# A change to a kernel

A Trainium2 kernel in Tile for eight cores. Each change is traced through the code before it is run; then its result is given, and at the end why.

## The inputs

From the reference program:

~~~python
D_MODEL = 1024
BATCH = 1
SEQ = 2048
DEPTH = 1
CHUNK = 64
N_HEADS_TOTAL = 16
HEAD_DIM = D_MODEL // N_HEADS_TOTAL
N_HEADS_A = 4
LEFT_CHUNKS = 8
BAND = (LEFT_CHUNKS + 1) * CHUNK
MAX_REL = 128
N_HEADS_B = 4
Q_BLOCK = 128
N_HEADS_C = 8
DECAY_LORA = D_MODEL // 16
AAA_LORA = D_MODEL // 16
GATE_LORA = D_MODEL // 8
WIDTH_A = N_HEADS_A * HEAD_DIM
WIDTH_B = N_HEADS_B * HEAD_DIM
WIDTH_C = N_HEADS_C * HEAD_DIM
MIX_WIDTH = WIDTH_A + WIDTH_B + WIDTH_C
COLS_A = 3 * WIDTH_A
COLS_B = 3 * WIDTH_B + N_HEADS_B
COLS_C = 3 * WIDTH_C + DECAY_LORA + AAA_LORA + GATE_LORA
IN_COLS = COLS_A + COLS_B + COLS_C
C_SPLITS = [int(s) for s in np.cumsum([WIDTH_C, WIDTH_C, WIDTH_C, DECAY_LORA, AAA_LORA])]
D_FF = ((8 * D_MODEL // 3 + 127) // 128) * 128
CONV_W = 3
RMS_EPS = 1e-6
LNX_EPS = 64e-5
NEG_INF = -1e30
kernel_name = "hybrid_chunked_fox_rwkv7_convglu"
_drawn_inputs = setup_float32
def setup_float32(seed: int = 0) -> dict:
    key = jax.random.key(0)
    ks = iter(jax.random.split(key, 32))
    nrm = lambda shape, s: jax.random.normal(next(ks), shape, jnp.float32) * s
    L = DEPTH
    return {
        "x": jax.random.normal(next(ks), (BATCH, SEQ, D_MODEL), jnp.float32),
        "mix_norm_g": 1.0 + nrm((L, D_MODEL), 0.02),
        "w_in": nrm((L, D_MODEL, IN_COLS), D_MODEL ** -0.5),
        "q_norm_a": 1.0 + nrm((L, HEAD_DIM), 0.02),
        "k_norm_a": 1.0 + nrm((L, HEAD_DIM), 0.02),
        "rel_bias": nrm((L, N_HEADS_A, 2 * MAX_REL + 1), 0.5),
        "q_norm_b": 1.0 + nrm((L, HEAD_DIM), 0.02),
        "k_norm_b": 1.0 + nrm((L, HEAD_DIM), 0.02),
        "forget_bias": 3.0 + nrm((L, N_HEADS_B), 0.5),
        "shift_mu": jax.random.uniform(next(ks), (L, COLS_C), jnp.float32),
        "w0": -2.0 + nrm((L, WIDTH_C), 0.5),
        "w2": nrm((L, DECAY_LORA, WIDTH_C), 0.5 * DECAY_LORA ** -0.5),
        "a0": nrm((L, WIDTH_C), 0.1),
        "a2": nrm((L, AAA_LORA, WIDTH_C), AAA_LORA ** -0.5),
        "g2": nrm((L, GATE_LORA, WIDTH_C), GATE_LORA ** -0.5),
        "k_k": 0.85 + nrm((L, N_HEADS_C, HEAD_DIM), 0.05),
        "k_a": 1.0 + nrm((L, N_HEADS_C, HEAD_DIM), 0.05),
        "r_k": nrm((L, N_HEADS_C, HEAD_DIM), 0.1),
        "lnx_g": 1.0 + nrm((L, WIDTH_C), 0.02),
        "lnx_b": nrm((L, WIDTH_C), 0.02),
        "w_out": nrm((L, MIX_WIDTH, D_MODEL), MIX_WIDTH ** -0.5),
        "ffn_norm_g": 1.0 + nrm((L, D_MODEL), 0.02),
        "w_up": nrm((L, D_MODEL, 2 * D_FF), D_MODEL ** -0.5),
        "conv_w": nrm((L, CONV_W, D_FF), CONV_W ** -0.5),
        "conv_b": nrm((L, D_FF), 0.02),
        "w_down": nrm((L, D_FF, D_MODEL), D_FF ** -0.5),
    }
def setup_float32(seed=0):
    import zlib
    import numpy as np
    out = dict(_drawn_inputs(seed))
    spreads = {}
    factors = {'mix_norm_g': 3.333,
     'q_norm_a': 8.0,
     'k_norm_a': 8.0,
     'rel_bias': 3.243,
     'q_norm_b': 8.0,
     'k_norm_b': 8.0,
     'w2': 2.832,
     'a0': 3.545,
     'k_k': 7.831,
     'lnx_g': 8.0,
     'lnx_b': 7.6,
     'ffn_norm_g': 3.843,
     'conv_b': 5.876}
    for name, (base, spread) in spreads.items():
        noise = np.random.default_rng([zlib.crc32(name.encode()), seed]).standard_normal(out[name].shape)
        drawn = base * np.exp(spread * noise) if base else spread * noise
        out[name] = __import__('jax').numpy.asarray(drawn.astype(out[name].dtype))
    for name, factor in factors.items():
        out[name] = (out[name] * factor).astype(out[name].dtype)
    return out
def setup_inputs():
    return {k: jnp.asarray(v).astype(jnp.bfloat16) for k, v in setup_float32(0).items()}
~~~

## The kernel

This version passes the check below. Parts that the changes do not touch are left out, as marked.

~~~python
from concourse import mybir
import concourse.bass as bass
from concourse.masks import make_identity
AF = mybir.ActivationFunctionType
OP = mybir.AluOpType
AX = mybir.AxisListType
bf = mybir.dt.bfloat16
f32 = mybir.dt.float32
NEG = -1e30
GROUPS = [list(range(8))]
EIGHT = ("core_a", "core_b", "hbm")
FOUR = ("core_a", "core_b")
def input_shard_spec():
    return {
        "rel_bias": (None, FOUR, None),
        "forget_bias": (None, FOUR),
        "w0": (None, EIGHT),
        "w2": (None, None, EIGHT),
        "a0": (None, EIGHT),
        "a2": (None, None, EIGHT),
        "g2": (None, None, EIGHT),
        "k_k": (None, EIGHT, None),
# ... lines 23 to 27 left out
def kernel(tc, ins, outs):
    nc = tc.nc
    T = 2048
    DC = 1024
# ... lines 32 to 34 left out
    def mm(out, l, r, start=True, stop=True):
        nc.tensor.matmul(out, l, r, start=start, stop=stop)
# ... lines 37 to 43 left out
    ps = est.enter_context(tc.psum_pool(name="ps", bufs=1))
    dr = est.enter_context(tc.tile_pool(name="dr", bufs=1, space=bass.MemoryType.DRAM))
    ACT = mybir.EngineType.Activation
    NOSYNC = mybir.DependencyInfo(mybir.DependencyClass.NoSync, mybir.DependencyReason.DATA)
    turn = [0]
    TAGB = {"r": 3, "s": 3, "o": 2}
    def pst(tag=None, dt=f32):
        if tag is None:
            tag = "rsorsors"[turn[0] % 8]
            turn[0] += 1
        return ps.tile([128, 512 if dt == f32 else 1024], dt, tag=tag, name="pst" + tag, bufs=TAGB[tag])
    def at(off, shape, dt, name, bufs=1):
        return big.tile(shape, dt, name=name, tag=name, offset=off, bufs=bufs)
    NF = 22
    FF = 2816
# ... lines 59 to 70 left out
    rr = at(R2 + 16384, [128, 1025], bf, "rr")
    wv = w_in.rearrange("(k p) c -> p k c", p=128)
    vrows = cst.tile([11, 128], bf, name="vrows")
    vrows2 = cst.tile([96, 128], bf, name="vrows2")
    grow = cst.tile([8, 128], bf, name="grow")
    lo, hi = slice(0, 64), slice(64, 128)
    def wload(eng, W, dst, width, src):
        eng.dma_start(out=W[:, :, dst:dst + width], in_=wv[:, :, src])
    def xload(h):
        for kt in range(8):
            nc.sync.dma_start(out=xT[:, kt, 16 + 1024 * h:16 + 1024 * h + 1024],
                              in_=x_d[1024 * h:1024 * h + 1024, 128 * kt:128 * kt + 128], transpose=True)
    CB = 1540
    v2 = lambda src: src.unsqueeze(0)
    SP = mybir.EngineType.SP
# ... lines 86 to 97 left out
    DVE = mybir.EngineType.DVE
    PE = mybir.EngineType.PE
    POOL = mybir.EngineType.Pool
# ... lines 101 to 112 left out
    ident = cst.tile([128, 128], bf, name="ident")
# ... lines 114 to 121 left out
    w2s = cst.tile([128, 64], bf, name="w2s")
    gd(out=w2s[0:64, :], in_=ins["w2"][0])
    gd(out=w2s[64:128, :], in_=ins["a2"][0])
    omr = cst.tile([128, 64], bf, name="omr")
    fb = cst.tile([128, 1], bf, name="fb")
    fbf = cst.tile([128, 1], f32, name="fbf")
    rows = cst.tile([128, 3, 64], bf, name="rows")
    g2s = cst.tile([128, 64], bf, name="g2s")
    tabr = at(RD + 12416, [1, 768], bf, "tabr")
    ext = dr.tile([1, 768], bf, name="ext")
    lev = {}
    def level_masks(ns):
      for n in ns:
          m = cst.tile([128, 128], bf, name=f"lev{n}")
          h = n // 2
          nc.gpsimd.memset(m[:], 0.0)
          v = m[:].rearrange("p (a b) -> p a b", b=n)
          nc.gpsimd.memset(v[:, :, 0:h], 1.0)
          nc.gpsimd.affine_select(out=v, in_=v, compare_op=OP.is_ge, fill=0.0, base=-h, pattern=[[-n, 128 // n], [0, n]], channel_multiplier=1)
          nc.gpsimd.affine_select(out=v, in_=v, compare_op=OP.is_ge, fill=0.0, base=n - 1, pattern=[[n, 128 // n], [0, n]], channel_multiplier=-1)
          nc.gpsimd.tensor_tensor(m[:], m[:], ident[:], op=OP.add)
          lev[n] = m
    nc.vector.memset(xT[:, :, 0:16], 0.0)
    ones = cst.tile([128, 128], bf, name="ones")
    nc.vector.memset(ones[:], 1.0)
    onef = cst.tile([128, 128], f32, name="onef")
    nc.vector.memset(onef[:], 1.0)
    epsb = cst.tile([128, 4], f32, name="epsb")
    nc.vector.memset(epsb[:, 0:1], 64e-5)
    nc.vector.memset(epsb[:, 1:2], 1e-6)
    blk = cst.tile([128, 128], bf, name="blk")
# ... lines 153 to 155 left out
    vf = cst.tile([128, 115], f32, name="vf")
    vo = cst.tile([128, 16], f32, name="vo")
    rkv = cst.tile([128, 2], bf, name="rkv")
    nc.vector.memset(rkv[:], 0.0)
    def fold(W, act=False):
        for kt in range(8):
            if act:
                nc.scalar.activation(W[:, kt, :], W[:, kt, :], AF.Copy, scale=vf[:, kt:kt + 1])
            else:
                nc.vector.tensor_scalar(W[:, kt, :], W[:, kt, :], vf[:, kt:kt + 1], None, op0=OP.mult)
    rTs = [cst.tile([128, 4], f32, name=f"rT{i}") for i in range(4)]
# ... lines 167 to 176 left out
    XO, PO, DO = RX + 22592, RX + 26688, RX + 29760
    vt = at(RX + 30592, [128, 16, 64], bf, "vt")
    rs = at(RX + 32640, [128, 1024], bf, "rs")
    ks = at(RX + 34688, [128, 1024], bf, "ks")
    rk = at(RX + 36736, [128, 1024], bf, "rk")
    was = at(RD + 14336, [128, T], bf, "was")
    fz = cst.tile([128, 16], f32, name="fz")
    xres = cst.tile([128, 8, 258], bf, name="xres")
    def proj(out, W, c0, rhs_of):
        for kt in range(8):
            mm(out, W[:, kt, c0:c0 + 128], rhs_of(kt), start=(kt == 0), stop=(kt == 7))
    def shift(dst, src, mcol, n0, n1):
        nc.vector.tensor_scalar(dst[:, n0:n1], src[:, 1 + n0:1 + n1], vo[:, mcol - 8:mcol - 7], None, op0=OP.mult)
        nc.vector.scalar_tensor_tensor(dst[:, n0:n1], src[:, n0:n1], vf[:, mcol:mcol + 1], dst[:, n0:n1], op0=OP.mult, op1=OP.add)
    def evac_rk(tb, prk):
        c0 = 512 * tb
        rb = rinv[:, 1 + c0:513 + c0]
        hf, o = tb // 2, (tb % 2) * 512
        nc.vector.tensor_tensor(kr[64 * hf:64 * hf + 64, 1 + o:513 + o], prk[64:128, :], rb[64:128, :], op=OP.mult)
        nc.vector.tensor_tensor(rr[64 * hf:64 * hf + 64, 1 + o:513 + o], prk[0:64, :], rb[0:64, :], op=OP.mult)
        if tb == 1:
            nc.vector.tensor_copy(kr[64:128, 0:1], kr[0:64, 1024:1025])
            nc.vector.tensor_copy(rr[64:128, 0:1], rr[0:64, 1024:1025])
    def rinv_of(tb, pp):
        c0 = 512 * tb
        nc.scalar.activation(rinv[:, 1 + c0:513 + c0], pp[:], AF.Ln, scale=1.0 / 1024, bias=epsb[:, 1:2])
        nc.scalar.activation(rinv[:, 1 + c0:513 + c0], rinv[:, 1 + c0:513 + c0], AF.Exp, scale=-0.5)
    def epsm_of(tb, pp):
        nc.vector.tensor_scalar(epsm[:, 512 * tb:512 * tb + 512], pp[:], 1e-6 / 1024, 1e-12, op0=OP.mult, op1=OP.add)
    def rT_of(tb):
        c0 = 512 * tb
        pr = pst("o")
        for j in range(4):
            mm(pr[:, j:j + 1], rinv[0:1, 1 + c0 + 128 * j:129 + c0 + 128 * j], onef[0:1, 0:1], start=(j == 0), stop=(j == 3))
        nc.vector.tensor_copy(rTs[tb][:], pr[:, 0:4])
    def values(tt):
        pv = pst("s")
        for kt in range(8):
            mm(pv[:, 0:193], xT[:, kt, 16 + 128 * tt:144 + 128 * tt], Wv[:, kt, :], start=(kt == 0), stop=(kt == 7))
        sc = rTs[tt // 4][:, tt % 4:tt % 4 + 1]
        nc.scalar.activation(vt[:, tt, :], pv[:, 0:64], AF.Copy, scale=sc)
        nc.scalar.activation(vAB[:, tt, :, 0:64], pv[:, 64:192].rearrange("p (a b) -> p a b", b=64), AF.Copy, scale=sc)
        nc.scalar.activation(fz[:, tt:tt + 1], pv[:, 192:193], AF.Copy, scale=sc)
    def squares(h, dve):
        xq = at(R2, [128, 8, 1024], bf, "xq")
        for kt in range(8):
            xs = xT[:, kt, 16 + 1024 * h:1040 + 1024 * h]
            if kt in dve:
                nc.vector.tensor_tensor(xq[:, kt, :], xs, xs, op=OP.mult)
            else:
                nc.scalar.activation(xq[:, kt, :], xs, AF.Square)
        return xq
    def ss_mm(pp, xq, kt, i):
        mm(pp[:], ones[:], xq[:, kt, 512 * i:512 * i + 512], start=(kt == 0), stop=(kt == 7))
    def rk_mm(pp, kt, tb):
        mm(pp[:], Wrk[:, kt, :], xT[:, kt, 16 + 512 * tb:528 + 512 * tb], start=(kt == 0), stop=(kt == 7))
    def lora_mm():
        pw = [pst("s"), pst("s")]
        for i in range(2):
            proj(pw[i][:, 0:257], Wl, 128 * i, lambda kt: xT[:, kt, bass.ds(pid * 256 + 15, 257)])
        return pw
    def lora(pw):
        ro = rinv[:, bass.ds(pid * 256, 257)]
        for i in range(2):
            nc.vector.tensor_tensor(lown[:, i, :], pw[i][:, 0:257], ro, op=OP.mult)
            nc.vector.tensor_scalar(lsh[:, i, :], lown[:, i, 1:257], vo[:, 7 + i:8 + i], None, op0=OP.mult)
            nc.vector.scalar_tensor_tensor(lsh[:, i, :], lown[:, i, 0:256], vf[:, 15 + i:16 + i], lsh[:, i, :], op0=OP.mult, op1=OP.add)
            if i == 0:
                nc.scalar.activation(lsh[0:64, 0, :], lsh[0:64, 0, :], AF.Tanh)
            else:
                nc.scalar.activation(lsh[:, 1, :], lsh[:, 1, :], AF.Sigmoid)
    def share():
        dst = [t_[:].rearrange("p (r c) -> p r c", r=8) for t_ in (was, gls)]
        with tc.collective(replica_groups=GROUPS, shared_outs=dst, sems=2) as cc:
            n_ = [cc.remote_dma_broadcast_einops(dst[i], lsh[:, i, :], remote_sem=cc.sems[i], repeat="R p c -> S p R c") for i in range(2)]
            for i in range(2):
                cc.wait_inc(cc.sems[i], n_[i], acquire=[dst[i]])
    ld = at(RD + 18432, [128, 8, 129], f32, "ld")
    av = at(RD + 22560, [128, 8, 128], bf, "av")
    def gates(q):
        pz = pst("r")
        pa_ = pst("r")
        for hf in range(2):
            cc0 = 1024 * hf + 512 * q
            mm(pz[64 * hf:64 * hf + 64, :], w2s[0:64, :], was[0:64, cc0:cc0 + 512])
            mm(pa_[64 * hf:64 * hf + 64, :], w2s[64:128, :], was[64:128, cc0:cc0 + 512])
        nc.scalar.activation(ld[:, 4 * q:4 * q + 4, 1:129], pz[:].rearrange("p (a b) -> p a b", b=128), AF.Sigmoid, bias=vf[:, 10:11])
        nc.scalar.activation(av[:, 4 * q:4 * q + 4, :], pa_[:].rearrange("p (a b) -> p a b", b=128), AF.Sigmoid, bias=vf[:, 11:12])
    def norm_sq(pp):
        sq = at(R2 + 36864, [128, 512], bf, "sq", bufs=2)
        nc.scalar.activation(sq[:], pp[:], AF.Square)
        return sq
    def norm_mm(sq, eps_ap, tag):
        p2 = pst(tag)
        mm(p2[:], blk[:], sq[:], start=True, stop=False)
        if len(eps_ap.shape) == 4:
            eps_ap = eps_ap.rearrange("p i o t -> p i (o t)")
            mm(p2[:].rearrange("p (i t) -> p i t", t=128), blk[:], eps_ap, start=False, stop=True)
        else:
            mm(p2[:], blk[:], eps_ap, start=False, stop=True)
        return p2
    def norm_fa(p2):
        fa = at(R2 + 32768, [128, 512], f32, "fa", bufs=2)
        nc.scalar.activation(fa[:], p2[:], AF.Ln, scale=1.0 / 64)
        nc.scalar.activation(fa[:], fa[:], AF.Exp, scale=-0.5)
        return fa
    def norm_out(pp, fa, gcol, dstA, dstB):
        nc.vector.scalar_tensor_tensor(dstA, pp[0:64, :], vf[0:64, gcol:gcol + 1], fa[0:64, :], op0=OP.mult, op1=OP.mult)
        nc.vector.scalar_tensor_tensor(dstB, pp[64:128, :], vf[64:128, gcol:gcol + 1], fa[64:128, :], op0=OP.mult, op1=OP.mult)
    def k_mm(tb, tag="r"):
        pk = pst(tag)
        proj(pk[:], Wk, 0, lambda kt: xT[:, kt, 16 + 512 * tb:528 + 512 * tb])
        return pk
    def k_eps(tb):
        return epsm[:, 512 * tb:512 * tb + 512]
    def q_eps(j):
        return epsm[:].rearrange("p (i two t) -> p i two t", two=2, t=128)[:, 4 * j:4 * j + 4, bass.ds(par, 1), :]
    def k_out(tb, pk, fa):
        norm_out(pk, fa, 17, kA[0:64, 512 * tb:512 * tb + 512], kB[0:64, 512 * tb:512 * tb + 512])
    def q_mm(j):
        pq = pst("s")
        own = xT[:, :, 16:16 + T].rearrange("p k (i two t) -> p k i two t", two=2, t=128)
        for kt in range(8):
            mm(pq[:].rearrange("p (i t) -> p i t", t=128), Wq[:, kt, :],
               own[:, kt, 4 * j:4 * j + 4, bass.ds(par, 1), :].rearrange("p i o t -> p i (o t)"), start=(kt == 0), stop=(kt == 7))
        return pq
    def q_out(j, pq, fa):
        norm_out(pq, fa, 18, qA[0:64, 512 * j:512 * j + 512], qB[0:64, 512 * j:512 * j + 512])
    m0 = at(RD + 24640, [128, 4, 129], f32, "m0")
    cl = at(RD + 26720, [128, 8, 129], f32, "cl")
    E5 = float(-0.6065306597126334)
    cm = cst.tile([128, 8], f32, name="cm")
    P = at(RD + 30848, [128, 8, 129], bf, "P")
    Pi = at(RD + 32928, [128, 8, 128], bf, "Pi")
    kq = at(RD + 34976, [128, 1024], bf, "kq")
    ksq = at(RD + 37024, [128, 1024], bf, "ksq")
    k2 = at(RD + 39072, [128, 1024], bf, "k2")
    AR = at(RD, [128, 8, 2, 128], bf, "AR")
    Bt = at(RD + 4096, [128, 8, 128], bf, "Bt")
    Kt = at(RD + 6144, [128, 8, 128], bf, "Kt")
    V = at(RD + 8192, [128, 16, 64], bf, "V")
    Sp = at(RD + 10240, [64, 17, 64], bf, "Sp")
    Vc = at(RX + 38784, [128, 16, 64], bf, "Vc")
    vm = cst.tile([128, 16], f32, name="vm")
    bon = cst.tile([128, 16], f32, name="bon")
    vs1 = at(R2 + 28672, [128, 16, 64], bf, "vs1")
    vs2 = at(R2 + 30720, [128, 16, 64], bf, "vs2")
    def vmix(q):
        sl = slice(8 * q, 8 * q + 8)
        nc.gpsimd.tensor_tensor(vs1[:, sl, :], vt[:, sl, :], omr[:].unsqueeze(1).to_broadcast([128, 8, 64]), op=OP.mult)
        nc.gpsimd.tensor_tensor(vs2[:, sl, :], vt[:, sl, :], rows[:, 0:1, :].to_broadcast([128, 8, 64]), op=OP.mult)
    def vshift(q):
        vq = V[:, 8 * q:8 * q + 8, :]
        sl = slice(8 * q, 8 * q + 8)
        pv = pst("s")
        sl = slice(8 * q, 8 * q + 8)
        fl = lambda t_: t_.rearrange("p a b -> p (a b)")
        mm(pv[:], ident[:], fl(vs1[:, sl, :]), start=True, stop=False)
        mm(pv[:], shm[:], fl(vs2[:, sl, :]), start=False, stop=False)
        f0 = 64 if q == 0 else 0
        mm(pv[:, f0:], shb[:], fl(vs2[:, 8 * q - (q > 0):8 * q + 7, :]), start=False, stop=True)
        nc.scalar.activation(vq, pv[:].rearrange("p (a b) -> p a b", b=64), AF.Copy)
        m_ = vm[:, 8 * q:8 * q + 8]
        nc.vector.reduce_sum(m_, vq, axis=AX.X)
        nc.vector.tensor_scalar(m_, m_, 1.0 / 64, None, op0=OP.mult)
        nc.gpsimd.tensor_tensor(Vc[:, 8 * q:8 * q + 8, :], vq, m_.unsqueeze(2).to_broadcast([128, 8, 64]), op=OP.subtract)
    v4 = lambda t_, q: t_[:, 512 * q:512 * q + 512].rearrange("p (a b) -> p a b", b=128)
    def prep_decay(q):
        cs = slice(4 * q, 4 * q + 4)
        nc.vector.tensor_tensor_scan(cl[:, cs].rearrange("p a b -> p (a b)"), m0[:].rearrange("p a b -> p (a b)"),
                                     ld[:, cs].rearrange("p a b -> p (a b)"), 0.0, op0=OP.mult, op1=OP.add)
        nc.vector.tensor_copy(cm[:, cs], cl[:, cs, 64])
        nc.vector.tensor_tensor(cl[:, cs], cl[:, cs], cm[:, cs].unsqueeze(2).to_broadcast([128, 4, 129]), op=OP.subtract)
    def decay_exp(q):
        cs = slice(4 * q, 4 * q + 4)
        nc.scalar.activation(P[:, cs], cl[:, cs], AF.Exp, scale=E5)
        nc.scalar.activation(Pi[:, cs], cl[:, cs, 1:129], AF.Exp, scale=-E5)
    def prep(q):
        cs = slice(4 * q, 4 * q + 4)
        f = slice(512 * q, 512 * q + 512)
        rn = rns[q]
        avf = av[:, cs].rearrange("p a b -> p (a b)")
        nc.gpsimd.tensor_scalar(k2[:, f], avf, vf[:, 13:14], vo[:, 5:6], op0=OP.mult, op1=OP.add)
        nc.gpsimd.tensor_tensor(k2[:, f], k2[:, f], ks[:, f], op=OP.mult)
        nc.vector.tensor_tensor(AR[:, cs, 1, :], v4(rs, q), P[:, cs, 1:129], op=OP.mult)
        nc.vector.scalar_tensor_tensor(kq[:, f], kq[:, f], float(2.0 ** 10), rn[:], op0=OP.mult, op1=OP.mult)
        nc.vector.tensor_tensor(ksq[:, f], kq[:, f], avf, op=OP.mult)
        nc.vector.tensor_tensor(Bt[:, cs], v4(ksq, q), Pi[:, cs], op=OP.mult)
        nc.vector.tensor_tensor(AR[:, cs, 0, :], v4(kq, q), P[:, cs, 0:128], op=OP.mult)
        nc.vector.tensor_tensor(Kt[:, cs], v4(k2, q), Pi[:, cs], op=OP.mult)
    def prep_late(q):
        cs = slice(4 * q, 4 * q + 4)
        f = slice(512 * q, 512 * q + 512)
        db = Dl[:, cs].unsqueeze(2).to_broadcast([128, 4, 128])
        nc.gpsimd.tensor_tensor(Bt2[:, cs], Bt[:, cs], db, op=OP.mult)
        nc.gpsimd.tensor_tensor(Kt2[:, cs], Kt[:, cs], db, op=OP.mult)
        nc.gpsimd.tensor_tensor(rk[:, f], rs[:, f], k2[:, f], op=OP.mult)
    nc.vector.memset(kA[64:128, :], -1.0)
    nc.vector.memset(kB[64:128, :], -1.0)
    pgv = pst("o", bf)
    nc.tensor.transpose(pgv[:, 0:8], grow[:], ident[0:8, 0:8])
    nc.vector.tensor_copy(vf[:, 0:8], pgv[:, 0:8])
    fold(Wrk)
    xq = squares(0, (0, 2, 4, 6, 7))
    fold(Wk)
# ... lines 382 to 384 left out
    for kt in range(8):
        for i in range(2):
            ss_mm(ss[i], xq, kt, i)
        for i in range(2):
            rk_mm(prk[i], kt, i)
    pk = [None] * 4
    rinv_of(0, ss[0])
    epsm_of(0, ss[0])
# ... lines 393 to 396 left out
    nc.tensor.transpose(pgv[:, 0:11], vrows[:], ident[0:11, 0:11])
    nc.vector.tensor_copy(vf[:, 8:19], pgv[:, 0:11])
    nc.vector.tensor_scalar(vo[:, 0:9], vf[:, 8:17], -1.0, 1.0, op0=OP.mult, op1=OP.add)
    nc.vector.tensor_scalar(vf[:, 18:19], vf[:, 18:19], 0.125, None, op0=OP.mult)
    nc.vector.tensor_copy(rkv[0:64, 0:1], vf[0:64, 14:15])
    nc.vector.tensor_copy(rkv[64:128, 1:2], vf[64:128, 14:15])
    pk[0] = k_mm(0)
    evac_rk(0, prk[0])
    rT_of(0)
    pk[1] = k_mm(1)
    evac_rk(1, prk[1])
    rT_of(1)
    fa0 = norm_mm(norm_sq(pk[0]), k_eps(0), "r")
    xq = squares(1, (0, 2, 4, 6, 7))
    values(0)
    values(1)
    fa1 = norm_mm(norm_sq(pk[1]), k_eps(1), "r")
    k_out(0, pk[0], norm_fa(fa0))
    values(2)
    k_out(1, pk[1], norm_fa(fa1))
    values(3)
    nc.gpsimd.memset(ld[:, :, 0:1], 0.0)
    nc.gpsimd.memset(vAB[:, :, :, 64:65], 1.0)
# ... lines 420 to 432 left out
    shm = cst.tile([128, 128], bf, name="shm")
    nc.gpsimd.memset(shm[:], 0.0)
    nc.gpsimd.affine_select(out=shm[:], in_=shm[:], compare_op=OP.not_equal, fill=1.0, base=-1, pattern=[[1, 128]], channel_multiplier=-1)
    shb = cst.tile([128, 128], bf, name="shb")
    nc.gpsimd.memset(shb[:], 0.0)
    nc.gpsimd.affine_select(out=shb[:, 0:1], in_=shb[:, 0:1], compare_op=OP.not_equal, fill=1.0, base=-127, pattern=[[0, 1]], channel_multiplier=1)
    lmask = cst.tile([128, 4, 128], bf, name="lmask")
# ... lines 440 to 444 left out
    m2T = cst.tile([128, 128], bf, name="m2T")
# ... lines 446 to 449 left out
    triu = cst.tile([128, 128], f32, name="triu")
    nc.gpsimd.affine_select(out=triu[:], in_=onef[:], compare_op=OP.is_ge, fill=0.0, base=0, pattern=[[1, 128]], channel_multiplier=-1)
    identf = cst.tile([128, 128], f32, name="identf")
    make_identity(nc, identf[:])
    level_masks((4, 8, 16))
    flip = cst.tile([128, 128], bf, name="flip")
    nc.gpsimd.memset(flip[:], 0.0)
    nc.gpsimd.affine_select(out=flip[:], in_=flip[:], compare_op=OP.not_equal, fill=1.0, base=-127, pattern=[[1, 128]], channel_multiplier=1)
    cwide = cst.tile([128, 384], bf, name="cwide")
    nc.gpsimd.memset(cwide[:], 0.0)
    nc.gpsimd.affine_select(out=cwide[:], in_=cwide[:], compare_op=OP.is_ge, fill=NEG, base=128, pattern=[[-1, 384]], channel_multiplier=1)
    maskB = cst.tile([128, 256], bf, name="maskB")
    nc.gpsimd.tensor_copy(maskB[:], cwide[:, bass.ds(par * (-128) + 128, 256)])
    nc.gpsimd.tensor_copy(fbf[:], fb[:])
    nc.gpsimd.tensor_scalar(omr[:], rows[:, 0, :], -1.0, 1.0, op0=OP.mult, op1=OP.add)
    nc.gpsimd.tensor_copy(tabr[:, 0:511], tabr[:, 511:512].to_broadcast([1, 511]))
    gd(out=ext[:], in_=tabr[:])
# ... lines 467 to 490 left out
    for tt in range(4, 7):
        values(tt)
    pk[2] = k_mm(2, "o")
    for q in range(2):
        f = slice(512 * q, 512 * q + 512)
        shift(ks, kr, 9, 512 * q, 512 * q + 512)
        nc.vector.tensor_scalar(kq[:, f], ks[:, f], vf[:, 12:13], None, op0=OP.mult)
        nc.vector.tensor_tensor(ksq[:, f], kq[:, f], kq[:, f], op=OP.mult)
    values(7)
    sq2 = norm_sq(pk[2])
    pk[3] = k_mm(3, "o")
    sq3 = norm_sq(pk[3])
    vmix(0)
    gates(0)
    gates(1)
    rns = []
    for q in range(2):
        pn = pst("r")
        mm(pn[:], blk[:], ksq[:, 512 * q:512 * q + 512])
        rn = at(R2 + 20480, [128, 512], f32, "rn", bufs=2)
        nc.vector.tensor_scalar(rn[:], pn[:], 1e-24, float(2.0 ** 20), op0=OP.max, op1=OP.mult)
        rns.append(rn)
    values(8)
    for n0 in (0, 512):
        shift(rs, rr, 8, n0, n0 + 512)
    values(9)
    back = nc.scalar.preload_act_table_set("natural_log_exp_and_others")
    prep_decay(0)
    prep_decay(1)
    values(10)
    values(11)
    for q in range(2):
        nc.scalar.activation(rns[q][:], rns[q][:], AF.Ln)
        nc.scalar.activation(rns[q][:], rns[q][:], AF.Exp, scale=-0.5)
        decay_exp(q)
    values(12)
    values(13)
    values(14)
    values(15)
    p2 = norm_mm(sq2, k_eps(2), "r")
    p3 = norm_mm(sq3, k_eps(3), "r")
    fk2 = norm_fa(p2)
    fk3 = norm_fa(p3)
    pq0 = q_mm(0)
    pq1 = q_mm(1)
    pool_region.close()
    Dl = cst.tile([128, 8], f32, name="Dl")
    D = cst.tile([64, 16], f32, name="D")
    Bt2 = at(RD + 22656, [128, 8, 128], bf, "Bt2")
    Kt2 = at(RD + 24704, [128, 8, 128], bf, "Kt2")
    def scales():
        nc.vector.tensor_tensor(Dl[:, 0:7], cl[:, 0:7, 128], cm[:, 1:8], op=OP.add)
        nc.vector.memset(Dl[:, 7:8], 0.0)
        cmx = cst.tile([64, 1], f32, name="cmx")
        nc.vector.tensor_copy(cmx[:], cm[64:128, 0:1])
        nc.vector.tensor_tensor(Dl[0:64, 7:8], cl[0:64, 7, 128:129], cmx[:], op=OP.add)
        nc.scalar.activation(Dl[:], Dl[:], AF.Exp, scale=E5)
        nc.vector.tensor_copy(D[:, 0:8], Dl[0:64, :])
        nc.vector.tensor_copy(D[:, 8:16], Dl[64:128, :])
    Atok = at(RD + 12416, [128, 16, 2, 64], bf, "Atok")
# ... lines 551 to 554 left out
    LM = at(R2, [128, 16, 4, 128], bf, "LM")
    TT = at(R2 + 16384, [128, 16, 128], bf, "TT")
    TN = at(R2 + 20480, [128, 16, 128], bf, "TN")
    AU = at(R2 + 24576, [128, 16, 2, 64], bf, "AU")
# ... lines 559 to 565 left out
    qof = lambda grp: (grp % 2, grp // 2)
    def tok(q, k_):
        src, dst, sgn = ((lambda c_: AR[:, c_, 0, :], Atok[:, :, 0, :], 1.0), (lambda c_: Bt2[:, c_, :], Bneg[:], -1.0),
                         (lambda c_: Kt2[:, c_, :], Ktok[:], 1.0))[k_]
        pb = pst("r", bf)
        for i in range(4):
            nc.tensor.transpose(pb[:, 128 * i:128 * i + 128], src(4 * q + i), ident[:])
        pv4 = pb[:, 0:512].rearrange("p (c h k) -> p h c k", h=2, k=64)
        for hf in range(2):
            nc.scalar.activation(dst[:, 8 * hf + 4 * q:8 * hf + 4 * q + 4], pv4[:, hf], AF.Copy, scale=sgn)
    def lm_mm(grp):
        cs = [4 * grp + i for i in range(4)]
        sl = slice(4 * grp, 4 * grp + 4)
        for j in cs:
            hs = slice(64 * (j // 8), 64 * (j // 8) + 64)
            c_ = j % 8
            pl = pst("r")
            ar = AR[hs, c_, :, :].rearrange("p a b -> p (a b)")
            mm(pl[:, 0:256], Bt[hs, c_, :], ar)
            mm(pl[:, 256:512], Kt[hs, c_, :], ar)
            lmj = LM[:, j].rearrange("p a b -> p (a b)")
            if j % 2 == 0:
                nc.vector.tensor_tensor(lmj, pl[:], lmask[:].rearrange("p a b -> p (a b)"), op=OP.mult)
            else:
                nc.scalar.activation(lmj[:, 0:256], pl[:, 0:256], AF.Copy, scale=-1.0)
                nc.scalar.activation(lmj[:, 256:512], pl[:, 256:512], AF.Copy)
                l4 = lmj.rearrange("p (a b t) -> p a b t", b=2, t=128)
                nc.gpsimd.affine_select(out=l4, in_=l4, compare_op=OP.is_ge, fill=0.0, base=-1, pattern=[[0, 2], [1, 2], [1, 128]], channel_multiplier=-1)
    def lm_fin(grp):
        cs = [4 * grp + i for i in range(4)]
        sl = slice(4 * grp, 4 * grp + 4)
        sel = nc.gpsimd.affine_select(out=LM[:, sl, 0, :], in_=LM[:, sl, 0, :], compare_op=OP.not_equal, fill=1.0, base=0, pattern=[[0, 4], [1, 128]],
                                channel_multiplier=-1)
        nc.vector.tensor_tensor(TT[:, sl], LM[:, sl, 0, :], b4(m2T), op=OP.mult)
        pb = pst("r", bf)
        for i, j in enumerate(cs):
            nc.tensor.transpose(pb[:, 128 * i:128 * i + 128], TT[:, j, :], ident[:])
        nc.scalar.activation(TN[:, sl].rearrange("p a b -> p (a b)"), pb[:, 0:512], AF.Copy)
        return sel
    def level_x(n, grp):
        px = pst("r")
        for i in range(4):
            j = 4 * grp + i
            mm(px[:, 128 * i:128 * i + 128], LM[:, j, 0, :], TN[:, j, :])
        X = at(XO, [128, 4, 128], bf, "X", bufs=4)
        nc.vector.tensor_tensor(X[:], p4(px), b4(lev[n]), op=OP.mult)
        return X
# ... lines 613 to 627 left out
    def mv(grp):
        cs = [4 * grp + i for i in range(4)]
        sl = slice(4 * grp, 4 * grp + 4)
        pm = pst("r")
        for i, j in enumerate(cs):
            mm(pm[:, 64 * i:64 * i + 64], LM[:, j, 2, :], Vc[:, j, :])
        nc.scalar.activation(Atok[:, sl, 1, :], pm[:, 0:256].rearrange("p (a b) -> p a b", b=64), AF.Copy)
    def fin1(grp):
        cs = [4 * grp + i for i in range(4)]
        sl = slice(4 * grp, 4 * grp + 4)
        pa_ = pst("r")
        for i, j in enumerate(cs):
            mm(pa_[:, 128 * i:128 * i + 128], TT[:, j, :], Atok[:, j].rearrange("p a b -> p (a b)"))
        nc.scalar.activation(AU[:, sl].rearrange("p a b c -> p a (b c)"), p4(pa_), AF.Copy)
    def fin2(grp):
        cs = [4 * grp + i for i in range(4)]
# ... lines 644 to 659 left out
    def pair(grp):
        pc = pst("r")
        for p in range(2):
            j = 4 * grp + 2 * p
            mm(pc[0:64, 64 * p:64 * p + 64], Na[:, 2 * grp + p, :], Gt[:, j + 1, :])
        for p in range(2):
            j = 4 * grp + 2 * p
            mm(pc[0:64, 128 + 64 * p:192 + 64 * p], Gt[:, j + 1, :], Hh[:, j, :])
        nc.scalar.activation(Gc[:, 2 * grp:2 * grp + 2].rearrange("p a b -> p (a b)"), pc[0:64, 0:128], AF.Copy)
        nc.vector.tensor_tensor(Hc[:, 2 * grp:2 * grp + 2], pc[0:64, 128:256].rearrange("p (a b) -> p a b", b=64),
                                Hh[:, 4 * grp:4 * grp + 4].rearrange("p (a two) b -> p a two b", two=2)[:, :, 1, :], op=OP.add)
    def fin3(grp):
        cs = [4 * grp + i for i in range(4)]
        sl = slice(4 * grp, 4 * grp + 4)
        hs = slice(64 * (grp // 2), 64 * (grp // 2) + 64)
        pr = pst("r")
        for i, j in enumerate(cs):
            mm(pr[hs, 128 * i:128 * i + 128], AU[:, j, 0, :], LM[:, j, 1, :])
        nc.vector.tensor_tensor(Rh[:, sl], pr[hs, :].rearrange("p (a b) -> p a b", b=128), AR[hs, 4 * (grp % 2):4 * (grp % 2) + 4, 1, :], op=OP.add)
    t1 = cst.tile([128, 16], f32, name="t1")
    t2 = cst.tile([128, 16], f32, name="t2")
    tot = cst.tile([128, 17], f32, name="tot")
    cr = cst.tile([16, 128], f32, name="cr")
    def forget_a():
        nc.vector.tensor_scalar(fz[:], fz[:], fbf[:, 0:1], None, op0=OP.add)
        nc.vector.tensor_scalar(t1[:], fz[:], -1.0, None, op0=OP.mult)
        nc.vector.tensor_tensor(t1[:], t1[:], fz[:], op=OP.max)
        nc.vector.tensor_scalar(t2[:], fz[:], -1.0, 0.0, op0=OP.mult, op1=OP.max)
        nc.vector.memset(tot[:, 0:1], 0.0)
        nc.scalar.activation(t1[:], t1[:], AF.Exp, scale=-1.0)
        nc.scalar.activation(t1[:], t1[:], AF.Ln, bias=onef[:, 0:1])
    def forget_b():
        nc.vector.tensor_tensor(t1[:], t1[:], t2[:], op=OP.add)
        pc = pst("o")
        mm(pc[:, 0:16], triu[:], t1[:])
        mm(pc[:, 16:32], onef[:], t1[:])
        return pc
    def forget_c(pc):
        nc.vector.tensor_tensor_scan(tot[:, 1:17], onef[:, 0:16], pc[:, 16:32], 0.0, op0=OP.mult, op1=OP.add)
        nc.vector.tensor_tensor(t2[:], pc[:, 0:16], tot[:, 0:16], op=OP.add)
        nc.tensor.transpose(pc[0:16, 128:256], t2[:], identf[:])
    def forget_d(pc):
        nc.vector.tensor_copy(cr[:], pc[0:16, 128:256])
        for i in range(3):
            ch = cst.tile([16, 128], bf, name=f"ch{i}")
            nc.vector.tensor_copy(ch[:], cr[:])
            if i < 2:
                nc.vector.tensor_tensor(cr[:], cr[:], ch[:], op=OP.subtract)
            last_row = nc.gpsimd.dma_start(out=kB[65 + i:66 + i, :].rearrange("o (a b) -> o a b", b=128), in_=ch[:])
        return last_row
    bandr = cst.tile([128, 640], bf, name="bandr")
    e0 = ext[:]
    nc.gpsimd.dma_start(out=bandr[:], in_=bass.AP(e0.tensor, e0.offset, [[1, 128], [1, 640]]))
    band = cst.tile([128, 640], bf, name="band")
    biasA = cst.tile([128, 768], bf, name="biasA")
    def bias_a():
        nc.gpsimd.memset(biasA[:], NEG)
        for c0, c1 in ((0, 512), (512, 640)):
            pf = pst("s")
            mm(pf[:, 0:c1 - c0], flip[:], bandr[:, c0:c1])
            nc.scalar.activation(band[:, c0:c1], pf[:, 0:c1 - c0], AF.Copy)
        nc.gpsimd.memset(band[0:64, 576:640], NEG)
        nc.gpsimd.memset(band[64:128, 0:64], NEG)
        nc.gpsimd.tensor_copy(biasA[:, bass.ds(par * 128, 640)], band[:])
    GG = at(RD + 26752, [128, 16, 64], bf, "GG")
    BB = at(RD + 28800, [128, 16, 64], bf, "BB")
# ... lines 726 to 729 left out
    s2 = cst.tile([128, 16], f32, name="s2")
# ... lines 731 to 735 left out
    def gate_mm(q):
        pg = pst("r")
        for i in range(8):
            j = 8 * q + i
            mm(pg[:, 64 * i:64 * i + 64], gls[:, 128 * j:128 * j + 128], g2s[:])
        nc.scalar.activation(gt[:, 8 * q:8 * q + 8, :].rearrange("p a b -> p (a b)"), pg[:], AF.Copy)
    def bonus():
        pbn = pst("r")
        for c_ in range(8):
            mm(pbn[:, 2 * c_:2 * c_ + 2], rk[:, 128 * c_:128 * c_ + 128], rkv[:])
        nc.vector.tensor_copy(bon[:].rearrange("p (h c) -> p c h", h=2), pbn[:, 0:16].rearrange("p (c h) -> p c h", h=2))
        nc.gpsimd.tensor_tensor(GG[:], gt[:], r16(1), op=OP.mult)
        nc.gpsimd.tensor_tensor(BB[:], V[:], bon[:].unsqueeze(2).to_broadcast([128, 16, 64]), op=OP.mult)
        nc.gpsimd.tensor_tensor(BB[:], BB[:], r16(2), op=OP.add)
        nc.gpsimd.tensor_tensor(BB[:], BB[:], gt[:], op=OP.mult)
# ... lines 751 to 767 left out
    def inner(q):
        pys[q] = pst("r")
        for i in range(8):
            j = 8 * q + i
            o = pys[q][:, 64 * i:64 * i + 64]
            mm(o, LM[:, j, 1, :], AU[:, j, 1, :], start=(i == 0), stop=False)
            mm(o, LM[:, j, 3, :], Vc[:, j, :], start=False, stop=False)
    def state(m):
        pS = pst("r")
        mm(pS[0:64, 0:64], Gc[:, m, :], Sp[:, 2 * m, :])
        nc.vector.tensor_tensor(Sp[:, 2 * m + 2, :], pS[0:64, 0:64], Hc[:, m, :], op=OP.add)
    def outer(q):
        pO = pst("r")
        for i in range(4):
            mm(pO[0:64, 64 * i:64 * i + 64], Gt[:, 8 * q + 2 * i, :], Sp[:, 8 * q + 2 * i, :])
        nc.vector.tensor_tensor(odd(Sp, q)[:, :, 1, :], pO[0:64, 0:256].rearrange("p (a b) -> p a b", b=64), odd(Hh, q)[:, :, 0, :], op=OP.add)
    def finish(q):
        for i in range(8):
            j = 8 * q + i
            mm(pys[q][:, 64 * i:64 * i + 64], Rh[:, j, :], Sp[:, j, :], start=False, stop=(i == 7))
        out_c(q, pys[q])
    def recurrence():
        order = (0, 2, 1, 3)
        steps = [(n, g_) for n in seq for g_ in (order if n < 128 else (0, 1, 2, 3))]
        Xn = level_x(*steps[0])
        for k_, (n, g_) in enumerate(steps):
            Xk = Xn
            if k_ + 1 < len(steps):
                Xn = level_x(*steps[k_ + 1])
            level_u(n, g_, Xk, k_ % 2 == 1)
            yield
            if 6 <= k_ < 12:
                tok((k_ - 6) // 3, (k_ - 6) % 3)
            if k_ in (12, 13):
                gate_mm(k_ - 12)
            if k_ == 14:
                bonus()
            if 15 <= k_ < 19:
                mv(order[k_ - 15])
            if n == 128:
                fin1(g_)
                if g_ > 0:
                    yield
                    fin2(g_ - 1)
                    yield
                if g_ > 1:
                    pair(g_ - 2)
            yield
        fin2(3)
        yield
        pair(2)
        state(0)
        fin3(0)
        yield
        pair(3)
        state(1)
        fin3(1)
        yield
        state(2)
        inner(0)
        yield
        state(3)
        outer(0)
        yield
        fin3(2)
        state(4)
        yield
        finish(0)
        yield
        state(5)
        fin3(3)
        yield
        inner(1)
        state(6)
        yield
        outer(1)
        yield
        finish(1)
        nc.vector.tensor_copy(sendC[:, 1:8, 0:2], sendC[:, 0:7, 256:258])
        yield
    seq = (4, 8, 16, 32, 64, 128)
    prep(0)
    lm_mm(0)
    lm_mm(2)
    prep(1)
    lm_fin(0)
    lm_mm(1)
    lm_fin(2)
    k_out(2, pk[2], fk2)
    lm_mm(3)
    steps = recurrence()
    next(steps)
    lm_fin(1)
    forget_a()
    k_out(3, pk[3], fk3)
    sq0 = norm_sq(pq0)
    next(steps)
    next(steps)
    last = lm_fin(3)
    vmix(1)
    scales()
    fpc = forget_b()
    sq1 = norm_sq(pq1)
    next(steps)
    next(steps)
    p2 = norm_mm(sq0, q_eps(0), "o")
    fa0 = norm_fa(p2)
    forget_c(fpc)
    next(steps)
    vshift(0)
    next(steps)
    q_out(0, pq0, fa0)
    rows_in = forget_d(fpc)
    p2 = norm_mm(sq1, q_eps(1), "o")
    fa1 = norm_fa(p2)
    next(steps)
    next(steps)
    q_out(1, pq1, fa1)
    vshift(1)
    next(steps)
    bias_a()
    pgv = pst("s", bf)
    nc.tensor.transpose(pgv[:, 0:96], vrows2[:], ident[0:96, 0:96])
    nc.vector.tensor_copy(vf[:, 19:115], pgv[:, 0:96])
    next(steps)
    il = contextlib.ExitStack()
    il.enter_context(tc.issue_after(last.ins))
    prep_late(0)
    prep_late(1)
# ... lines 897 to 900 left out
    wo = at(RO, [128, 8, 1024], bf, "wo")
    wod = ins["w_out"][0]
    wl = []
    wl.append(nc.sync.dma_start(out=wo[0:64, 0:4, :], in_=wod[0:256, :].rearrange("(h p) c -> p h c", p=64)))
    wl.append(nc.sync.dma_start(out=wo[64:128, 0:4, :], in_=wod[256:512, :].rearrange("(h p) c -> p h c", p=64)))
    wl.append(nc.sync.dma_start(out=wo[:, 4:8, :], in_=wod[512:1024, :].rearrange("(h p) c -> p h c", p=128)))
    wud = ins["w_up"][0].rearrange("(k p) (g c) -> p k g c", p=128, g=2)
    wu = [at(R1, [128, 8, 2, 1408], bf, "wu0")]
    for s_ in range(2):
        for g_ in range(2):
            wl.append(nc.sync.dma_start(out=wu[0][:, :, g_, 704 * s_:704 * s_ + 704], in_=wud[:, :, g_, 704 * s_:704 * s_ + 704]))
    tc.add_manual_dep(wl[0].ins, rows_in.ins.name, mybir.DependencyInfo(mybir.DependencyClass.Sync, mybir.DependencyReason.DATA), reason="small loads first")
    for a_, b_ in zip(wl[1:], wl[:-1]):
        tc.add_manual_dep(a_.ins, b_.ins.name, NOSYNC, reason="load order")
# ... lines 915 to 917 left out
    def pass1(i, q_t, k_t, blocks, m_ap, m_from):
# ... lines 919 to 922 left out
        for b_ in range(nbank):
# ... lines 924 to 928 left out
            if ms:
                mo = (4 * b_ + ms[0] - m_from) * 128
                mm(pS[:, 128 * ms[0]:w_], ident[:], m_ap[:, mo:mo + w_ - 128 * ms[0]], start=False, stop=True)
            nc.vector.reduce_max(mb[:] if nbank == 1 else mx[:, b_:b_ + 1], pS[:, 0:w_], axis=AX.X)
            if b_ == nbank - 1 and nbank > 1:
                nc.vector.reduce_max(mb[:], mx[:, 0:nbank], axis=AX.X)
            yield mb
    def max_row(i, q_t, mb):
        po = pst("o")
        mm(po[0:1, 128:256], mb[:], ident[:])
        nc.vector.tensor_copy(q_t[64:65, 128 * i:128 * i + 128], po[0:1, 128:256])
        return po
    def pass2(po, i, q_t, k_t, v_t, blocks, m_ap, m_from, ycol):
        nb = len(blocks)
        nbank = (nb + 3) // 4
        held = None
        def weigh(b_, bl, pT):
            for x_, kb in enumerate(bl):
                mm(po[:, 0:65], pT[:, 128 * x_:128 * x_ + 128], vAB[:, kb, v_t, :], start=(b_ == 0 and x_ == 0),
                   stop=(b_ == nbank - 1 and x_ == len(bl) - 1))
        for b_ in range(nbank):
# ... lines 950 to 958 left out
            pT = at(PO, [128, 512], bf, "pT", bufs=3)
            nc.scalar.activation(pT[:, 0:w_], pS[:, 0:w_], AF.Exp)
            if held:
                weigh(*held)
# ... lines 963 to 977 left out
    def attend():
        mbs, pos = {}, {}
        for t_ in range(18):
            a_ = pass1(*jobs[t_][0]) if t_ < 16 else iter(())
            c_ = pass2(pos[t_ - 2], *jobs[t_ - 2][1]) if t_ >= 2 else iter(())
            first = True
            go_a = go_c = True
            while go_a or go_c:
                r_ = next(a_, None)
                go_a = r_ is not None
                if go_a:
                    mbs[t_] = r_
                if first and 1 <= t_ < 17:
                    j_ = jobs[t_ - 1][0]
                    pos[t_ - 1] = max_row(j_[0], j_[1], mbs[t_ - 1])
                first = False
                go_c = next(c_, 0) is None
                yield
    g1, g2 = steps, attend()
    for k_ in range(60):
        next(g1, None)
        for _ in range(2 if k_ >= 40 else 1 if k_ % 3 < 2 else 0):
            next(g2, None)
    for g_ in (g1, g2):
        for _ in g_:
            pass
    pb = pst("s", bf)
    for i in range(8):
        nc.tensor.transpose(pb[:, 128 * i:128 * i + 128], yAB[:, i, :], ident[:])
    nc.vector.tensor_copy(sendAB[:, :, 2:130], pb[:].rearrange("p (a b) -> p a b", b=128))
    nc.vector.tensor_copy(sendAB[:, 1:8, 0:2], sendAB[:, 0:7, 128:130])
    region.close()
    il.close()
    act = at(RX, [128, NF, 256], bf, "act")
    x1 = at(RX + 11264, [128, 8, 258], f32, "x1")
    x1b = at(RX + 19520, [128, 8, 258], bf, "x1b")
    x1q = at(RX + 23648, [128, 8, 258], bf, "x1q")
# ... lines 1015 to 1017 left out
    mC = at(RX + 35040, [128, 4, 258], bf, "mC")
    with tc.collective(replica_groups=GROUPS, shared_outs=[recvAB[:]], sems=1) as cc:
        (rv,) = cc.sems
        n_ = cc.remote_dma_broadcast_einops(recvAB[:], sendAB[:], remote_sem=rv, rearrange="R p S c -> S p R c")
        cc.wait_inc(rv, n_, acquire=[recvAB[:]])
    with tc.collective(replica_groups=GROUPS, shared_outs=[recvC[:]], sems=1) as cc:
        (rv,) = cc.sems
        n_ = cc.remote_dma_broadcast_einops(recvC[:], sendC[:], remote_sem=rv, rearrange="R p S c -> S p R c")
# ... lines 1026 to 1030 left out
    rC = recvC[:].rearrange("p (h two) c -> p h two c", two=2)
    nc.vector.tensor_tensor(mC[:], rC[:, :, 0, :], rC[:, :, 1, :], op=OP.add)
    wu.append(at(R2, [128, 8, 2, 1408], bf, "wu1"))
    prev = None
# ... lines 1035 to 1039 left out
    wd = at(RD, [128, NF, 1024], bf, "wd")
    wdd = ins["w_down"][0].rearrange("(k p) c -> p k c", p=128)
    for s_ in range(2):
        dmas.append(nc.sync.dma_start(out=wd[:, 11 * s_:11 * s_ + 11, :], in_=wdd[:, 11 * s_:11 * s_ + 11, :]))
    for a_, b_ in zip(dmas[1:], dmas[:-1]):
        tc.add_manual_dep(a_.ins, b_.ins.name, NOSYNC, reason="load order")
    pos = [pst() for _ in range(8)]
    for c_ in range(8):
        for k_ in range(4):
            mm(pos[c_][:, 0:258], wo[:, k_, 128 * c_:128 * c_ + 128], mAB[:, k_, :], start=(k_ == 0), stop=False)
    for c_ in range(8):
        po = pos[c_]
        for k_ in range(4):
            mm(po[:, 0:258], wo[:, 4 + k_, 128 * c_:128 * c_ + 128], mC[:, k_, :], start=False, stop=(k_ == 3))
        nc.vector.tensor_tensor(x1[:, c_, :], po[:, 0:258], xres[:, c_, :], op=OP.add)
        nc.scalar.activation(h2[:, c_, :], x1[:, c_, :], AF.Copy, scale=vf[:, 19 + c_:20 + c_])
        nc.scalar.activation(x1q[:, c_, :], x1[:, c_, :], AF.Square)
        nc.gpsimd.tensor_copy(x1b[:, c_, :], x1[:, c_, :])
# ... lines 1058 to 1067 left out
        for k_ in range(8):
            mm(pg[:, 0:258], w_[:, k_, 0, fo:fo + 128], h2[:, k_, :], start=(k_ == 0), stop=(k_ == 7))
        pv = pst()
        for k_ in range(8):
# ... lines 1072 to 1103 left out
~~~

## The check

Each version is built for the chip and then run in the instruction-level simulator with its race detector on. The run must end, and the outputs must be finite and agree with the reference within bounds. A version can fail by a data race, a semaphore race, a deadlock, NaN or inf, wrong values, a read of memory that it has not written, or a refusal by the build. The simulator fills memory that was never written with NaN and refuses most reads of bytes that still belong to an earlier tile. Tile gives a tile its slot at its first write; tiles of one tag take their slots in the order in which the code first writes them, while other ready work may be reordered; a deadlock over slots is found when the kernel is built.

## Change 1, to the kernel above

~~~diff
--- before.py
+++ after.py
@@ -293,8 +293,8 @@
         return epsm[:].rearrange("p (i two t) -> p i two t", two=2, t=128)[:, 4 * j:4 * j + 4, bass.ds(par, 1), :]
     def k_out(tb, pk, fa):
         norm_out(pk, fa, 17, kA[0:64, 512 * tb:512 * tb + 512], kB[0:64, 512 * tb:512 * tb + 512])
-    def q_mm(j):
-        pq = pst("s")
+    def q_mm(j, tag):
+        pq = pst(tag)
         own = xT[:, :, 16:16 + T].rearrange("p k (i two t) -> p k i two t", two=2, t=128)
         for kt in range(8):
             mm(pq[:].rearrange("p (i t) -> p i t", t=128), Wq[:, kt, :],
@@ -351,18 +351,21 @@
         cs = slice(4 * q, 4 * q + 4)
         nc.scalar.activation(P[:, cs], cl[:, cs], AF.Exp, scale=E5)
         nc.scalar.activation(Pi[:, cs], cl[:, cs, 1:129], AF.Exp, scale=-E5)
+    def prep_k2(q):
+        f = slice(512 * q, 512 * q + 512)
+        avf = av[:, 4 * q:4 * q + 4].rearrange("p a b -> p (a b)")
+        nc.gpsimd.tensor_scalar(k2[:, f], avf, vf[:, 13:14], vo[:, 5:6], op0=OP.mult, op1=OP.add)
+        nc.gpsimd.tensor_tensor(k2[:, f], k2[:, f], ks[:, f], op=OP.mult)
     def prep(q):
         cs = slice(4 * q, 4 * q + 4)
         f = slice(512 * q, 512 * q + 512)
         rn = rns[q]
         avf = av[:, cs].rearrange("p a b -> p (a b)")
-        nc.gpsimd.tensor_scalar(k2[:, f], avf, vf[:, 13:14], vo[:, 5:6], op0=OP.mult, op1=OP.add)
-        nc.gpsimd.tensor_tensor(k2[:, f], k2[:, f], ks[:, f], op=OP.mult)
-        nc.vector.tensor_tensor(AR[:, cs, 1, :], v4(rs, q), P[:, cs, 1:129], op=OP.mult)
         nc.vector.scalar_tensor_tensor(kq[:, f], kq[:, f], float(2.0 ** 10), rn[:], op0=OP.mult, op1=OP.mult)
         nc.vector.tensor_tensor(ksq[:, f], kq[:, f], avf, op=OP.mult)
         nc.vector.tensor_tensor(Bt[:, cs], v4(ksq, q), Pi[:, cs], op=OP.mult)
         nc.vector.tensor_tensor(AR[:, cs, 0, :], v4(kq, q), P[:, cs, 0:128], op=OP.mult)
+        nc.vector.tensor_tensor(AR[:, cs, 1, :], v4(rs, q), P[:, cs, 1:129], op=OP.mult)
         nc.vector.tensor_tensor(Kt[:, cs], v4(k2, q), Pi[:, cs], op=OP.mult)
     def prep_late(q):
         cs = slice(4 * q, 4 * q + 4)
@@ -510,29 +513,9 @@
         rn = at(R2 + 20480, [128, 512], f32, "rn", bufs=2)
         nc.vector.tensor_scalar(rn[:], pn[:], 1e-24, float(2.0 ** 20), op0=OP.max, op1=OP.mult)
         rns.append(rn)
-    values(8)
-    for n0 in (0, 512):
-        shift(rs, rr, 8, n0, n0 + 512)
-    values(9)
     back = nc.scalar.preload_act_table_set("natural_log_exp_and_others")
-    prep_decay(0)
-    prep_decay(1)
-    values(10)
-    values(11)
-    for q in range(2):
-        nc.scalar.activation(rns[q][:], rns[q][:], AF.Ln)
-        nc.scalar.activation(rns[q][:], rns[q][:], AF.Exp, scale=-0.5)
-        decay_exp(q)
-    values(12)
-    values(13)
-    values(14)
-    values(15)
-    p2 = norm_mm(sq2, k_eps(2), "r")
-    p3 = norm_mm(sq3, k_eps(3), "r")
-    fk2 = norm_fa(p2)
-    fk3 = norm_fa(p3)
-    pq0 = q_mm(0)
-    pq1 = q_mm(1)
+    prep_k2(0)
+    prep_k2(1)
     pool_region.close()
     Dl = cst.tile([128, 8], f32, name="Dl")
     D = cst.tile([64, 16], f32, name="D")
@@ -846,25 +829,50 @@
         nc.vector.tensor_copy(sendC[:, 1:8, 0:2], sendC[:, 0:7, 256:258])
         yield
     seq = (4, 8, 16, 32, 64, 128)
+    def rn_exp(q):
+        nc.scalar.activation(rns[q][:], rns[q][:], AF.Ln)
+        nc.scalar.activation(rns[q][:], rns[q][:], AF.Exp, scale=-0.5)
+        decay_exp(q)
+    prep_decay(0)
+    shift(rs, rr, 8, 0, 512)
+    pq0 = q_mm(0, "s")
+    rn_exp(0)
     prep(0)
+    values(8)
+    values(9)
+    prep_decay(1)
     lm_mm(0)
+    shift(rs, rr, 8, 512, 1024)
+    rn_exp(1)
     lm_mm(2)
+    values(10)
+    p2 = norm_mm(sq2, k_eps(2), "r")
+    lm_fin(0)
     prep(1)
-    lm_fin(0)
+    fk2 = norm_fa(p2)
+    values(11)
+    p3 = norm_mm(sq3, k_eps(3), "r")
+    lm_fin(2)
+    fk3 = norm_fa(p3)
+    k_out(2, pk[2], fk2)
     lm_mm(1)
-    lm_fin(2)
-    k_out(2, pk[2], fk2)
+    values(12)
+    k_out(3, pk[3], fk3)
     lm_mm(3)
+    values(13)
+    pq1 = q_mm(1, "o")
     steps = recurrence()
     next(steps)
+    values(14)
+    values(15)
     lm_fin(1)
     forget_a()
-    k_out(3, pk[3], fk3)
     sq0 = norm_sq(pq0)
     next(steps)
     next(steps)
     last = lm_fin(3)
-    vmix(1)
+    with tc.issue_after(last.ins):
+        vmix(1)
     scales()
     fpc = forget_b()
     sq1 = norm_sq(pq1)
@@ -996,7 +1004,7 @@
     g1, g2 = steps, attend()
     for k_ in range(60):
         next(g1, None)
-        for _ in range(2 if k_ >= 40 else 1 if k_ % 3 < 2 else 0):
+        for _ in range(2 if k_ >= 40 else 1 if k_ % 8 < 7 else 0):
             next(g2, None)
     for g_ in (g1, g2):
         for _ in g_:
~~~

### Trace

1. Hunks in order.
 - `q_mm(j, tag)`: PSUM tag becomes an argument.
 - `prep_k2(q)` splits the two Pool writes of `k2` out of `prep`; the `AR[:, cs, 1, :]` product moves three lines down.
 - Removed before `pool_region.close()`: `values(8..15)`, both `rs` shifts, both `prep_decay`, the `rns` Ln/Exp with `decay_exp`, `norm_mm`/`norm_fa` of `sq2`, `sq3`, both `q_mm`. `prep_k2(0)`, `prep_k2(1)` go in.
 - Those pieces return between `prep`, `lm_mm` and `lm_fin`; `pq0` on "s", `pq1` on "o"; `lm_fin(0)` now precedes `prep(1)`; `vmix(1)` goes under `issue_after(last.ins)`.
 - Interleave of `attend`: `k_ % 8 < 7` replaces `k_ % 3 < 2`.

2. `k2`. Its operands are `av` (both `gates` calls earlier), `ks` (shifted earlier), `vf[:, 13:14]`, and `vo[:, 5:6]` from `vo[:, 0:9]`. All are in SBUF, as Pool needs. `Kt` in `prep` and `rk` in `prep_late` read `k2` afterwards. Closed.

3. `rs` and decay. `shift(rs, rr, 8, 0, 512)` precedes `prep(0)`, which reads `rs` columns 0 to 511; the second shift precedes `prep(1)`. `prep_decay(0)` writes `cl[:, 0:4]` and `cm[:, 0:4]` before `rn_exp(0)` calls `decay_exp(0)`; `prep_decay(1)` precedes `rn_exp(1)`. `P` and `Pi` of each half are therefore written before their `prep`. The reordered `AR[:, cs, 1, :]` line shares no output with its neighbours and still precedes `lm_mm`.

4. Chunk indices. `lm_mm(0)` takes j = 0..3, partitions 0 to 63, c_ = 0..3. `lm_mm(2)` takes j = 8..11, partitions 64 to 127, c_ = 0..3. Both need only `prep(0)`. `lm_mm(1)` and `lm_mm(3)` have c_ = 4..7 and follow `prep(1)`. The first `next(steps)` calls `level_x` for groups 0 and 2, whose `lm_fin` is done. The third reaches group 1, after `lm_fin(1)`; the fifth reaches group 3, after `lm_fin(3)`. Each read has its writer.

5. Overlaid offsets in R2. `LM` covers 0 to 16384. `TT` covers 16384 to 20480, over `rr` (16384 to 18434); the last `rr` shift precedes `lm_fin(0)`, the first writer of `TT`. `TN` covers 20480 to 24576, exactly the two `rn` buffers (2 x 2048). Is `rns[1]` overwritten before `prep(1)` reads it? In code order `lm_fin(0)` writes `TN` first and `prep(1)` reads `rns[1]` afterwards.

6. A tile gets its slot at its first write, and the release of `rn` depends on all its accessors, the `kq` line of `prep(1)` among them. So the ACT write of `TN` must wait for that DVE line. Does that line wait on `TN`? It needs `kq` and the Exp of `rn_exp(1)`; the rest of `prep(1)` needs `av`, `Pi`, `P`, `rs`, `k2`. None comes from `lm_fin(0)`. `TT` is on DVE but does not need `TN`. The tile `pb` of `lm_fin(0)` stays on "r" meanwhile, and `prep(1)` uses no PSUM. The write of `TN` is on ACT and that line on DVE, so it can run first: a delay, not a cycle.

7. Tag "r", three slots, in order: lm_mm(0) four tiles, lm_mm(2) four, `p2`, `pb` of lm_fin(0), `p3`, `pb` of lm_fin(2). `p2` is freed by the Ln of `norm_fa(p2)`. With `p2`, `pb`, `p3` in the three slots, the next `pb` takes that of `p2` or the first `pb`. `p3` is freed by its own Ln. No hold loops.

8. Tag "o", two slots: `pk[2]`, `pk[3]`, `pq1`, `fpc`, p2 for j=0, p2 for j=1. `pq1` follows both `k_out` calls. It is held until `q_out(1)`, and `fpc` until the `cr` copy of `forget_d`, so at the first `norm_mm(sq0, q_eps(0), "o")` both slots are taken. Does `forget_d` depend on that p2? `forget_c` reads `pc` and transposes `t2`; `forget_d` copies `pc[0:16, 128:256]`. Neither reads `fa0`. The transposition and the DVE lines may be scheduled ahead of the waiting matmul. Then p2 for j=0 takes the slot of `fpc`, its Ln frees it, p2 for j=1 follows, and `q_out(1)` frees `pq1`. The cost is time, with no cycle.

9. Tag "s", three slots: `pq0` stays until `q_out(0)`; values(8) to (15) and `vshift(0)` circulate in the other two. `values` evacuates on ACT without needing `pq0`. Closed.

10. Moved values. `vt` rows 8 to 15 and `fz` columns 8 to 15 are written by `values(15)` at the latest; `forget_a` and `vmix(1)` come after. `vmix(0)` reads only rows 0 to 7. The edge from `vmix(1)` to `last` orders two Pool instructions, and `last` depends on `LM`, not on `vs1` or `vs2`. `vshift(1)` comes later.

11. `sq` and `fa`, two buffers each: `sq2`, `sq3` are read before `sq0`, `sq1` take their buffers; `fk2`, `fk3` end at the two `k_out` calls before `fa0`. Closed.

12. Activation tables: Copy, Ln and Exp follow `back`; the sigmoids of `gates` precede it in code. The Trainium skill's ScalarE page puts copy in every set and exp with ln in the named set, and the back end inserts the needed loads.

13. Longer lives of `Wv`, `Wq`. Their offsets are in left-out lines. If `Wq` or `Wv` lay beneath `AR` (RD to RD+4096), `prep(0)` would wait on q_mm(1), which waits through "o" on `k_out(2)`, thus on `p2`, which follows `lm_mm(0)` on "r": a cycle. No printed line places them there. The verdict does not rest on it.

14. Interleave: over k_ = 0..39, trips with k_ % 8 = 7 occur five times, so 35 steps of `attend` instead of 27; both generators are drained afterwards. The printed recurrence allocates on "r" and the printed `attend` lines use "o" and PO, so neither waits for the other's slots. Parts of `pass1`, `pass2` and `out_c` are left out.

15. Weighing. The riskiest new access is the read of `rns[1]` in `prep(1)` after `TN` is first written in code order; the release of `rn`, dependent on `scalar_tensor_tensor(kq[:, f], ... rn[:])`, holds `TN` back. Next is "o" held by `pq1` and `fpc`, opened by `forget_d`. Both close as delays. The forecast is a pass; the remaining danger is a slot deadlock at build through an unseen offset.

Verdict before the run: it passes the check (chance of passing: 64 in 100).

### Result

The version deadlocked.

~~~text
concourse.bass_interp.DeadlockException: Deadlock detected!
Tile psto_1150 (needed by I-1151, InstMatmult from kernel.py::36) is waiting for a slot of tag 'o' of pool 'ps' (bufs=2); all of that tag's slots are held by psto_1008, psto_1126.
If the tiles on a line above must be live at the same time, raise bufs= for their tag or give some of them another tag.
Core 0, ins I-1152, InstMatmult from kernel.py::36 deadlocked waiting for instruction I-1151, InstMatmult from kernel.py::36 to start in instruction I-1152
Core 0, ins I-1154, InstActivation from kernel.py::280 deadlocked waiting for instruction I-1152, InstMatmult from kernel.py::36 to complete in instruction I-1154
Core 0, ins I-1154, InstActivation from kernel.py::280 deadlocked waiting for instruction I-1151, InstMatmult from kernel.py::36 to complete in instruction I-1154
Core 0, ins I-1155, InstActivation from kernel.py::281 deadlocked waiting for instruction I-1154, InstActivation from kernel.py::280 to complete in instruction I-1155
Core 0, ins I-1158, InstMatmult from kernel.py::683 deadlocked waiting for instruction I-1152, InstMatmult from kernel.py::36 to start in instruction I-1158
Core 0, ins I-1160, InstMatmult from kernel.py::36 deadlocked waiting for instruction I-1158, InstMatmult from kernel.py::683 to start in instruction I-1160
Core 0, ins I-1161, InstMatmult from kernel.py::36 deadlocked waiting for instruction I-1160, InstMatmult from kernel.py::36 to start in instruction I-1161
Core 0, ins I-1163, InstActivation from kernel.py::338 deadlocked waiting for instruction I-1161, InstMatmult from kernel.py::36 to complete in instruction I-1163
Core 0, ins I-1163, InstActivation from kernel.py::338 deadlocked waiting for instruction I-1162, InstMatmult fr
~~~

## Trying a fix

Step 8 counted the two holders of "o" rightly: psto_1008 fits `pq1` and psto_1126 fits `fpc`, with psto_1150 the `p2` of `norm_mm(sq0, q_eps(0), "o")`. Its escape fails. I-1158, the transpose in `forget_c`, is queued on TensorE behind I-1152 of that norm, so `forget_d` never frees `fpc`. The printed message is cut after I-1163. `pq1 = q_mm(1, "o")` set it off. A repair must let this norm start without a slot of "o"; tag "r" does that and leaves `pq1` where the change put it. The second query norm stands after the transpose and the `cr` copy, so it can wait for `fpc`.

~~~diff
--- before.py
+++ after.py
@@ -879,5 +879,5 @@
     next(steps)
     next(steps)
-    p2 = norm_mm(sq0, q_eps(0), "o")
+    p2 = norm_mm(sq0, q_eps(0), "r")
     fa0 = norm_fa(p2)
     forget_c(fpc)
~~~

On "r" the first query norm waits only for tiles that the recurrence evacuates, and its own slot is freed by the Ln of `norm_fa`. The transpose then runs, the `cr` copy frees `fpc`, and the second norm takes that slot beside `pq1`. The new risk is one more short-lived tile among three "r" slots next to the left-out `level_u`. The longer interleave with `attend` has not been reached yet and could still hide a fault. Chance of passing: 85 in 100.

The patched version passed the check.

The run confirms that the cause is right and that the norm of `sq1` may stay on "o". It does not show the left-out `level_u`, and the patched version was not run on a chip. The patch cures the fault and gives up one "r" slot for a short time.

"A repair must let this norm start without a slot of "o"" is too narrow: `pq1` could change tag.

## Why change 1 failed

The deciding rule comes from the message: here a TensorE instruction waits for the earlier one to start, so the transpose does not pass the blocked matmul, although it writes another tile. The other holder gives no way out, since `q_out(1, pq1, fa1)` needs `fa1`, which comes from a still later matmul.

In the kernel before the change `pq1` sat on "s", so "o" held no more than `fpc` and `p2` here.

On a chip. The build stops while the instructions are being ordered, so no program exists and nothing reaches a chip.

The trace in hindsight. Step 8 went wrong. It listed both holders correctly, then closed on "The transposition and the DVE lines may be scheduled ahead of the waiting matmul". That was assumed from the absence of a data dependence; here the message shows that the transpose does not pass the matmul that waits for a slot.

The printed order gave the warning: `norm_mm(sq0, q_eps(0), "o")` stands before `forget_c(fpc)`, while `pq1` and `fpc` are both live, so three tiles meet two slots. Step 15 repeated the error by calling this a delay.

Step 13 raised a possible cycle through unseen offsets. Its path through `q_mm(1)` fits `Wq` alone, since `Wv` is read by the `values` calls. The patched version keeps the moved work and completes, so it does not have that fault. Step 1 miscounts one move: the `AR[:, cs, 1, :]` product passes four lines (`kq`, `ksq`, `Bt` and `AR[:, cs, 0, :]`), not three, which does not touch the fault. The count in step 14 (35 against 27) is right.

To carry over. When a change moves a long-lived PSUM tile to another tag, count the live tiles of that tag at every later first write in code order. Check whether the TensorE instruction that leads to a slot's release comes after the matmul waiting for that slot.
